# A change to a kernel

A Trainium2 kernel in raw Bass. Each change is traced through the code before it is run; then its result is given, and at the end why.

## The inputs

From the reference program:

~~~python
D_MODEL = 1024
BATCH = 1
SEQ = 256
DEPTH = 2
N_ATTN_HEADS = 8
HEAD_DIM = 64
ATTN_WIDTH = N_ATTN_HEADS * HEAD_DIM
CONV_WIDTH = D_MODEL - ATTN_WIDTH
CONV_GROUPS = 8
MIX_WIDTH = ATTN_WIDTH + CONV_WIDTH
CONV_KERNEL = 31
IDX_HEADS = 8
IDX_DIM = 64
TOPK_KEYS = 256
ROPE_THETA = 500000.0
ROPE_DIM = HEAD_DIM // 4
Q_BLOCK = 128
PEER_HEADS = 8
PEER_KEYS = 128
PEER_EXPERTS = PEER_KEYS * PEER_KEYS
PEER_QDIM = 256
PEER_TOPK = 16
PEER_BLOCK = 128
NORM_EPS = 1e-6
IN_SIZES = (ATTN_WIDTH, ATTN_WIDTH, ATTN_WIDTH, IDX_HEADS * IDX_DIM, IDX_DIM, IDX_HEADS, 2 * CONV_WIDTH)
IN_COLS = 3 * ATTN_WIDTH + IDX_HEADS * IDX_DIM + IDX_DIM + IDX_HEADS + 2 * CONV_WIDTH
kernel_name = "hymba_dsa_conformer_peer_trunk"
F32 = jnp.float32
_drawn_inputs = setup_inputs
def setup_inputs(seed: int = 0) -> dict:
    key = jax.random.key(seed)
    ks = jax.random.split(key, 24)
    n = jax.random.normal
    L, D = DEPTH, D_MODEL
    x = n(ks[0], (BATCH, SEQ, D), F32)
    c = n(ks[1], (BATCH, D), F32)
    positions = jnp.broadcast_to(jnp.arange(SEQ, dtype=jnp.int32)[None, :], (BATCH, SEQ))
    w_ada = n(ks[2], (L, D, 6 * D), F32) * (0.5 * D ** -0.5)
    b_ada = n(ks[3], (L, 6 * D), F32) * 0.02
    w_in = n(ks[4], (L, D, IN_COLS), F32) * D ** -0.5
    q_norm_g = 1.0 + 0.02 * n(ks[5], (L, HEAD_DIM), F32)
    k_norm_g = 1.0 + 0.02 * n(ks[6], (L, HEAD_DIM), F32)
    idx_k_ln_g = 1.0 + 0.02 * n(ks[7], (L, IDX_DIM), F32)
    idx_k_ln_b = 0.02 * n(ks[8], (L, IDX_DIM), F32)
    conv_dw = n(ks[9], (L, CONV_KERNEL, CONV_WIDTH), F32) * CONV_KERNEL ** -0.5
    conv_b = 0.02 * n(ks[10], (L, CONV_WIDTH), F32)
    conv_ln_g = 1.0 + 0.02 * n(ks[11], (L, CONV_WIDTH), F32)
    conv_ln_b = 0.02 * n(ks[12], (L, CONV_WIDTH), F32)
    out_g_attn = 1.0 + 0.02 * n(ks[13], (L, ATTN_WIDTH), F32)
    out_g_conv = 1.0 + 0.02 * n(ks[14], (L, CONV_WIDTH), F32)
    w_out = n(ks[15], (L, MIX_WIDTH, D), F32) * MIX_WIDTH ** -0.5
    peer_wq = n(ks[16], (L, D, PEER_HEADS * PEER_QDIM), F32) * D ** -0.5
    peer_sub_keys = n(ks[17], (L, PEER_HEADS, 2, PEER_KEYS, PEER_QDIM // 2), F32) * (PEER_QDIM // 2) ** -0.5
    peer_u = n(ks[18], (L, PEER_EXPERTS, D), F32) * D ** -0.5
    peer_v = n(ks[19], (L, PEER_EXPERTS, D), F32) * PEER_HEADS ** -0.5
    return {"x": x, "c": c, "positions": positions, "w_ada": w_ada, "b_ada": b_ada,
            "w_in": w_in, "q_norm_g": q_norm_g, "k_norm_g": k_norm_g,
            "idx_k_ln_g": idx_k_ln_g, "idx_k_ln_b": idx_k_ln_b, "conv_dw": conv_dw,
            "conv_b": conv_b, "conv_ln_g": conv_ln_g, "conv_ln_b": conv_ln_b,
            "out_g_attn": out_g_attn, "out_g_conv": out_g_conv, "w_out": w_out,
            "peer_wq": peer_wq, "peer_sub_keys": peer_sub_keys, "peer_u": peer_u,
            "peer_v": peer_v}
def setup_inputs(seed=0):
    import zlib
    import numpy as np
    out = dict(_drawn_inputs(seed))
    spreads = {}
    factors = {'q_norm_g': 6.37,
     'k_norm_g': 6.756,
     'idx_k_ln_g': 2.854,
     'idx_k_ln_b': 3.391,
     'conv_b': 3.435,
     'conv_ln_g': 4.477,
     'conv_ln_b': 4.922,
     'out_g_attn': 5.047,
     'out_g_conv': 4.95}
    for name, (base, spread) in spreads.items():
        noise = np.random.default_rng([zlib.crc32(name.encode()), seed]).standard_normal(out[name].shape)
        drawn = base * np.exp(spread * noise) if base else spread * noise
        out[name] = __import__('jax').numpy.asarray(drawn.astype(out[name].dtype))
    for name, factor in factors.items():
        out[name] = (out[name] * factor).astype(out[name].dtype)
    return out
~~~

## The kernel

This version passes the check below. Parts that the changes do not touch are left out, as marked.

~~~python
from contextlib import ExitStack
import numpy as np
import concourse.bass as bass
from concourse import mybir
F32 = mybir.dt.float32
F32R = mybir.dt.float32r
I32 = mybir.dt.int32
U32 = mybir.dt.uint32
ALU = mybir.AluOpType
ACT = mybir.ActivationFunctionType
AX = mybir.AxisListType
P = 128
# ... lines 13 to 17 left out
RING = 7
WSLOTS = 3
class Chain:
    def __init__(self, eng, step_sem):
        self.eng, self.step_sem, self.count = eng, step_sem, {}
        self.i, self.per, self.start = None, {}, {}
    def lag(self, ins):
        self(ins, wait=False)
        if self.count[self.step_sem] > 1:
            self.eng.wait_ge(self.step_sem, self.count[self.step_sem] - 1)
    def settle(self):
        self.eng.wait_ge(self.step_sem, self.count[self.step_sem])
    def __call__(self, ins, sem=None, wait=True):
# ... lines 31 to 34 left out
        if wait:
            self.eng.wait_ge(s, n if self.i is None else n + self.i * self.per[s])
    def enter(self, i, per):
        self.i, self.per, self.start = i, per, dict(self.count)
    def leave(self, iterations):
        for s, n in self.per.items():
            assert self.count.get(s, 0) - self.start.get(s, 0) == n
            self.count[s] = self.start.get(s, 0) + n * iterations
        self.i = None
def plan(depth):
# ... lines 45 to 114 left out
        job("s", l, 3, 0)
        job("s", l, 3, 1)
        if more:
            ada(ADA_TAIL)
        job("eT", l, 0)
        job("eT", l, 1)
# ... lines 121 to 126 stand in the diff
ADA_TAIL = [(1, b) for b in range(4, 12)]
def trunk(nc, x, c, positions, w_ada, b_ada, w_in, q_norm_g, k_norm_g, idx_k_ln_g, idx_k_ln_b,
          conv_dw, conv_b, conv_ln_g, conv_ln_b, out_g_attn, out_g_conv, w_out, peer_wq,
          peer_sub_keys, peer_u, peer_v, out):
    _, T, D = x.shape
    L = w_ada.shape[0]
    DH = q_norm_g.shape[1]
    TAPS, CW = conv_dw.shape[1:]
# ... lines 135 to 139 left out
    KT = D // P
    CT = CW // P
    HP = peer_sub_keys.shape[1]
    NK = peer_sub_keys.shape[3]
    SEL = min(256, T // 4)
    CU0 = 3 * AW + NI * DH + DH + NI
    assert (T, D, NH, DH, CW, NK, HP) == (256, 1024, 8, 64, 512, 128, 8) and L == 2
    seq = plan(L)
    blocks = [n for kind, n in seq if kind == "block"]
    jobs = [n for kind, n in seq if kind == "job"]
    job_at = {n: i for i, n in enumerate(jobs)}
# ... lines 151 to 160 left out
    scratch = nc.dram_tensor("mod_rows", [L, 6 * D], F32, kind="Internal").ap()
    with ExitStack() as ctx:
        def sb(name, shape, dt=F32):
            return ctx.enter_context(nc.sbuf_tensor(name, shape, dt))
        def sem(name):
            return ctx.enter_context(nc.semaphore(name))
        xs = sb("xs", [P, 2, D])
        h2hi = sb("h2hi", [P, KT, T], F32R)
        h2lo = sb("h2lo", [P, KT, T], F32R)
        u_raw = sb("u_raw", [P, 2, D])
        v_raw = sb("v_raw", [P, 2, D])
        uT_hi = sb("uT_hi", [P, KT, P], F32R)
        uT_lo = sb("uT_lo", [P, KT, P], F32R)
        v_hi = sb("v_hi", [P, 2, D], F32R)
        v_lo = sb("v_lo", [P, 2, D], F32R)
        c_hi = sb("c_hi", [P, 2, T], F32R)
        c_lo = sb("c_lo", [P, 2, T], F32R)
        gel = sb("gel", [P, 2, T])
        ident = sb("ident", [P, P])
# ... lines 180 to 182 left out
        selT = sb("selT", [P, 3, T])
        bias = sb("bias", [P, 2, T])
# ... lines 185 to 191 left out
        ccol = sb("ccol", [P, KT])
        cact = sb("cact", [P, KT])
# ... lines 194 to 203 left out
        arena = sb("arena", [P, P * T])
        gates = arena[:, :].rearrange("p (i t) -> p i t", t=T)
        top = [0]
        def cut(n, at=None):
# ... lines 208 to 210 left out
            assert a + n <= P * T
# ... lines 212 to 221 left out
        hT = cut(KT * T).rearrange("p (k t) -> p k t", k=KT)
# ... lines 223 to 231 left out
        qT = cut(4 * T).rearrange("p (j t) -> p j t", j=4)
        kT = cut(4 * T).rearrange("p (j t) -> p j t", j=4)
        qiT = cut(4 * T).rearrange("p (j t) -> p j t", j=4)
        kiT = cut(T)
# ... lines 236 to 238 left out
        HCW = TAPS - 1 + T
        hc = cut(CT * HCW).rearrange("p (j t) -> p j t", j=CT)
        acc = cut(CT * T).rearrange("p (j t) -> p j t", j=CT)
# ... lines 242 to 253 left out
        qpT = cut(16 * T, CV0).rearrange("p (g t) -> p g t", g=16)
        TK0 = CV0 + 16 * T
# ... lines 256 to 262 left out
        ps = ctx.enter_context(nc.psum_tensor("ps", [P, 8, 512], F32))
        full = [sem(f"bank{b}_full") for b in range(RING)]
        free = [sem(f"bank{b}_free") for b in range(RING)]
# ... lines 266 to 272 left out
        dve_step = sem("dve_step")
# ... lines 274 to 294 left out
        h2lo_done = sem("h2lo_done")
# ... lines 296 to 317 left out
        gexp_done = sem("gexp_done")
        sel_ready = sem("sel_ready")
        selT_ready = sem("selT_ready")
        hot_ready = sem("hot_ready")
        hot2_ready = sem("hot2_ready")
# ... lines 323 to 333 stand in the diff
        gelu_done = sem("gelu_done")
        c_done = sem("c_done")
        y_mm = sem("y_mm")
        x_done = sem("x_done")
        out_stored = sem("out_stored")
        def bank(name):
            n = job_at[name]
            return n % RING, n // RING + 1
        def wait_full(eng, name):
            b, n = bank(name)
            eng.wait_ge(full[b], n)
            return ps[:, b, :]
        cand_start = [at + (a - a0) * nb for at, a0, na, nb in CAND_ROWS for a in range(a0, a0 + na)]
        mod_order = [(n[1], n[2]) for n in blocks if n[0] == "ada"]
# ... lines 348 to 365 stand in the diff
        def stage(m):
            return gel[:, m % 2, 0:P]
        def loads(l, j, k):
# ... lines 369 to 374 stand in the diff
        def gate_batches(eng, batch):
            with eng.Fori(0, NBATCH // 8) as i:
                for k in range(8):
                    batch(i * 8 + k, i * (8 * BT) + k * BT, k)
        block_ctx = ctx.enter_context(nc.Block())
        @block_ctx.sync
        def _(sp):
            sp.dma_start(ccol[:, :], c[0, :].rearrange("(p k) -> p k", k=KT)).then_inc(c_landed, 16)
            sp.dma_start(xs[:, :, :], x[0].rearrange("(a p) d -> p a d", p=P)).then_inc(x_landed, 16)
            def load_block(n):
                name = blocks[n]
                slot = n % WSLOTS
                if n >= WSLOTS:
                    b, k = bank(last_job[blocks[n - WSLOTS]])
                    sp.wait_ge(full[b], k)
                w = wring[:, slot, :].rearrange("p (k n) -> p k n", k=KT)
# ... lines 391 to 393 left out
                if name[0] == "ada":
                    src = w_ada[l].rearrange("(p k) n -> p k n", k=KT)[:, :, name[2] * 512:name[2] * 512 + 512]
                    sp.dma_start(w, src).then_inc(got, 16)
                    sp.dma_start(brow(n), b_ada[l:l + 1, name[2] * 512:name[2] * 512 + 512]).then_inc(got, 16)
# ... lines 398 to 414 left out
                for dst, src in pieces:
                    sp.dma_start(dst, src).then_inc(got, 16)
            n = 0
            for l in range(L):
                while n < len(blocks) and (blocks[n][1] == l or blocks[n][0] == "ada"):
                    if l and n == block_at[("cu1", l)]:
# ... lines 421 to 438 stand in the diff
        @block_ctx.gpsimd
        def _(pool):
            seq_ = Chain(pool, pool_step)
            seq_(pool.memset(ident[:, :], 0.0))
            seq_(pool.affine_select(out=ident[:, :], in_=ident[:, :], compare_op=ALU.not_equal, fill=1.0,
# ... lines 444 to 453 left out
            for i, first in enumerate(cand_start):
                seq_(pool.memset(row_start[:, i:i + 1], float(first)))
# ... lines 456 to 466 left out
            def mod_rows(l, first, last):
                m = mod_order.index((l, last))
                for i in range(2):
                    pool.wait_ge(mod_stored[i], 16 * ((m - i) // 2 + 1))
            def spread(dst, src, landed):
                pool.dma_start(dst, src).then_inc(landed, 16)
            for l in range(L):
                if l:
                    pool.wait_ge(c_done, l * NSTEP)
# ... lines 476 to 495 left out
                seq_(pool.tensor_scalar(o, hc[:, ct, 0:T], cwT[:, ct, 0:1], cwT[:, ct, TAPS:TAPS + 1],
                                        ALU.mult, ALU.add))
                for i in range(1, TAPS):
                    p = tap_tmp[:, i % 2, 0:T]
                    seq_(pool.tensor_scalar(p, hc[:, ct, i:i + T], cwT[:, ct, i:i + 1], None, ALU.mult))
# ... lines 501 to 509 left out
                for t in range(2):
                    wait_full(pool, ("cT", l, t))
                mod_rows(l, 6, 9)
                for i in range(2):
                    spread(modb[:, i, :], scratch[l, (3 + i) * D:(4 + i) * D].partition_broadcast(P), mod2_landed)
                for t in range(2):
# ... lines 516 to 521 stand in the diff
                    g = selT[:, 2, bass.ds(t0, BT)].unsqueeze(2).to_broadcast([P, BT, P])
                    pool.tensor_tensor(hot, hot, g, ALU.mult).then_inc(gated, 1)
                gate_batches(pool, gate_batch)
                mod_rows(l, 10, 11)
                pool.wait_ge(c_done, (l + 1) * NSTEP)
                spread(gmod, scratch[l, 5 * D:6 * D].partition_broadcast(P), gate_landed)
        @block_ctx.tensor
        def _(pe):
# ... lines 530 to 535 left out
            def use_block(*name):
# ... lines 537 to 542 left out
                return wring[:, slot, :].rearrange("p (k n) -> p k n", k=KT)
            def open_job(*name):
                next_is("job", name)
                b, n = bank(name)
                if n > 1:
                    pe.wait_ge(free[b], n - 1)
                return b, ps[:, b, :]
# ... lines 550 to 553 left out
            def ada(layer, blk):
                w = use_block("ada", layer, blk)
                b, o = open_job("ada", layer, blk)
                for k in range(KT + 1):
                    for q in range(4):
                        cols = slice(q * P, (q + 1) * P)
                        if k < KT:
                            lhs, rhs = cact[:, k:k + 1].to_broadcast([P, 32]), w[:, k, cols]
                        else:
                            lhs, rhs = ident[0:1, 0:1].to_broadcast([1, 32]), brow(state["block"])[:, cols]
                        ins = pe.matmul(o[32 * q:32 * q + 32, 0:P], lhs, rhs, start=k == 0, stop=k == KT)
                ins.then_inc(full[b], 1)
            def turn4(name, srcs, width=P):
                b, o = open_job(*name)
                for i, s in enumerate(srcs):
                    n = s.shape[0]
                    ins = pe.transpose(o[:, i * n:(i + 1) * n], s, ident[0:n, 0:n])
                ins.then_inc(full[b], 1)
            def proj(w, name, lhs, width):
                b, o = open_job(*name)
                mm_all(o[:, 0:width], [(lhs[:, k, :], w[:, k, 0:width]) for k in range(KT)]).then_inc(full[b], 1)
# ... lines 575 to 578 left out
            for l in range(L):
# ... lines 580 to 588 left out
                def conv_proj(w, ct):
                    b, o = open_job("cv", l, ct)
                    for s in range(2):
                        col = s * 256 + (ct % 2) * P
                        ins = mm_all(o[:, s * T:(s + 1) * T],
                                     [(w[:, k, col:col + P], hT[:, k, :]) for k in range(KT)])
# ... lines 595 to 638 left out
                def values(n):
# ... lines 640 to 643 left out
                    for i, h in enumerate(heads):
                        for kb in range(nk // P):
                            ins = pe.matmul(ps[:, 7, h * DH:(h + 1) * DH],
# ... lines 647 to 696 left out
                for blk in range(4):
                    w = use_block("wq", l, blk)
                    for s in range(2):
                        b, o = open_job("qp", l, blk, s)
                        for i in range(2):
                            col = (2 * s + i) * P
                            ins = mm_all(o[:, i * T:(i + 1) * T],
                                         [(w[:, k, col:col + P], hT[:, k, :]) for k in range(KT)])
                        ins.then_inc(full[b], 1)
                    if l == 0:
                        for a in ADA_MID[blk]:
                            ada(*a)
                    if blk:
                        subkeys(blk - 1)
                subkeys(3)
# ... lines 712 to 717 stand in the diff
                    for i in range(3):
                        ins = pe.transpose(o[:, i * P:(i + 1) * P], seln[:, t, i, :, :].rearrange("p h k -> p (h k)"),
                                           ident[:, :])
                    ins.then_inc(full[b], 1)
                last_jobs = jobs[:job_at[("eT", l, 1)] + 1][-RING:]
                for name in last_jobs:
                    b, n = bank(name)
                    pe.wait_ge(free[b], n)
                if l == 0:
                    pe.sem_inc(gate_mm, 4)
                def gate_batch(n, t0, k):
# ... lines 729 to 734 stand in the diff
                                        start=True, stop=True)
                    ins.then_inc(gate_mm, 1)
                gate_batches(pe, gate_batch)
                def turn(j, k):
                    pe.wait_ge(u_landed[k % 2], loads(l, j, k))
                    for q in range(2):
                        for i in range(4):
                            d = 4 * q + i
                            ins = pe.transpose(ps[:, q, i * P:(i + 1) * P], u_raw[:, k % 2, d * P:(d + 1) * P],
                                               ident[:, :])
                        ins.then_inc(uT_turned, 1)
                def activations(j, k):
                    jj = j + l * NSTEP
                    pe.wait_ge(uThi_done, jj * 2 + 2)
                    pe.wait_ge(uTlo_done, jj * 2 + 2)
                    o = ps[:, 2 + k % 2, 0:T]
                    for d in range(KT):
                        pe.matmul(o, uT_hi[:, d, :], h2hi[:, d, :], start=d == 0, stop=False)
                        pe.matmul(o, uT_hi[:, d, :], h2lo[:, d, :], start=False, stop=False)
                        ins = pe.matmul(o, uT_lo[:, d, :], h2hi[:, d, :], start=False, stop=d == KT - 1)
                    ins.then_inc(act_mm, 1)
                def outputs(j, k):
                    jj = j + l * NSTEP
                    pe.wait_ge(c_done, jj + 1)
                    pe.wait_ge(vlo_done, jj + 1)
                    s = k % 2
                    for t in range(2):
                        for q in range(2):
                            o = ps[:, 4 + 2 * t + q, :]
                            ts, qs = slice(t * P, (t + 1) * P), slice(q * 512, (q + 1) * 512)
                            pe.matmul(o, c_hi[:, s, ts], v_hi[:, s, qs], start=k == 0, stop=False)
                            pe.matmul(o, c_hi[:, s, ts], v_lo[:, s, qs], start=False, stop=False)
                            ins = pe.matmul(o, c_lo[:, s, ts], v_hi[:, s, qs], start=False, stop=k == NSTEP - 1)
# ... lines 768 to 781 stand in the diff
        def _(act):
            seq_ = Chain(act, act_step)
            def take(name, fn, signal=None, wait=False):
                o = wait_full(act, name)
                b, _ = bank(name)
                ins = fn(o)
                ins.then_inc(free[b], 1)
            n_mod = [0]
            def ada(layer, blk):
# ... lines 791 to 794 left out
                b, n = bank(name)
                if m >= 2:
                    act.wait_ge(mod_stored[m % 2], 16 * (m // 2))
                act.copy(stage(m), o[:, 0:P]).then_inc(free[b], 1)
                act.wait_ge(free[b], n)
# ... lines 800 to 808 left out
            for l in range(L):
                def evac(name, dst, sem_done, scale=None, src=None):
                    o = wait_full(act, name)
                    b, n = bank(name)
                    s = o if src is None else src(o)
                    ins = act.copy(dst, s) if scale is None else act.mul(dst, s, scale)
                    ins.then_inc(free[b], 1)
                    act.wait_ge(free[b], n)
                    act.sem_inc(sem_done, 1)
                def four(o):
                    return o.rearrange("p (k t) -> p k t", k=4)
                evac(("wT", l), cwT[:, :, :].rearrange("p j t -> p (j t)"), cw_ready,
                     src=lambda o: o[:, 0:CT * (TAPS + 1)])
                for t in range(2):
                    for q in range(2):
                        evac(("hT", l, t, q), hT[:, 4 * q:4 * q + 4, t * P:(t + 1) * P], hT_ready, src=four)
                def sigmoid(n, ct):
# ... lines 826 to 828 left out
                    act.activation(sig[:, n % 2, :], o[:, T:2 * T], ACT.Sigmoid).then_inc(sig_ready, 1)
# ... lines 830 to 833 left out
                for t in range(2):
                    o = wait_full(act, ("ki", l, t))
                    seq_(act.mul(wis[:, t, :], o[:, DH:DH + NI], float(NI) ** -0.5), wait=False)
                    evac(("ki", l, t), pjh[:, t, 32, :], proj_ready, src=lambda o: o[:, 0:DH])
# ... lines 838 to 840 left out
                for t in range(2):
                    evac(("iT", l, t), qiT[:, :, t * P:(t + 1) * P], idxT_ready, src=four)
                evac(("kiT", l), kiT, idxT_ready, src=lambda o: o[:, 0:T])
                for n in range(6):
                    name = ("dot", l, n)
                    o = wait_full(act, name)
                    b, k = bank(name)
                    if n >= 2:
                        act.wait_ge(relu_used, 6 * l + n - 1)
                    act.activation(relu[:, n % 2, :], o, ACT.Relu, scale=float(DH) ** -0.5).then_inc(free[b], 1)
                    act.wait_ge(free[b], k)
                    act.sem_inc(relu_ready, 1)
                for t in range(2):
                    evac(("qT", l, t), qT[:, :, t * P:(t + 1) * P], qkT_ready, src=four)
                    evac(("kT", l, t), kT[:, :, t * P:(t + 1) * P], qkT_ready, src=four)
# ... lines 856 to 858 left out
                def take_mixed(t):
                    for q in range(2):
                        evac(("mT", l, t, q), hT[:, 4 * q:4 * q + 4, t * P:(t + 1) * P], mixedT_ready, src=four)
                def take_h2(t):
                    for q in range(2):
                        o = wait_full(act, ("h2T", l, t, q))
                        act.copy(h2hi[:, 4 * q:4 * q + 4, t * P:(t + 1) * P], four(o)).then_inc(act_hi, 1)
                        act.wait_ge(act_hi, 4 * l + 2 * t + q + 1)
                        evac(("h2T", l, t, q), hT[:, 4 * q:4 * q + 4, t * P:(t + 1) * P], h2T_ready, src=four)
                for n in range(6):
# ... lines 869 to 877 left out
                    act.sem_inc(exp_ready, 1)
# ... lines 879 to 899 left out
                        for a in ADA_MID[blk]:
                            ada(*a)
                    if blk:
                        scores(blk - 1)
                scores(3)
# ... lines 905 to 910 stand in the diff
                    act.activation(g, g, ACT.Exp).then_inc(gexp_done, 1)
                    evac(("eT", l, t), selT[:, :, t * P:(t + 1) * P], selT_ready,
                         src=lambda o: o[:, 0:3 * P].rearrange("p (a t) -> p a t", a=3))
                if l == 0:
# ... lines 915 to 922 stand in the diff
                    for q in range(2):
# ... lines 924 to 936 stand in the diff
                    if l or k >= 2:
                        act.wait_ge(c_done, jj - 1)
                    act.activation(gel[:, k % 2, :], ps[:, 2 + k % 2, 0:T], ACT.Gelu).then_inc(gelu_done, 1)
# ... lines 940 to 946 stand in the diff
            asked = [0]
            def rsqrt(last):
                seq_(last, rsqrt_asked, wait=False)
                asked[0] += 1
                dve.wait_ge(rsqrt_done, asked[0])
            def take(name):
                return wait_full(dve, name)
            def give(ins, name):
                b, n = bank(name)
                ins.then_inc(free[b], 1)
                dve.wait_ge(free[b], n)
            tt, ts, stt = dve.tensor_tensor, dve.tensor_scalar, dve.scalar_tensor_tensor
# ... lines 959 to 961 left out
            for s in range(2):
                for t in range(2):
                    seq_(ts(rope[:, s, t, :], invf[:, :], posf[:, t:t + 1], None, ALU.mult))
# ... lines 965 to 967 left out
            for s in range(2):
                seq_(ts(ropek[:, s], rope[:, s], 1.0 / (2 * np.pi), 0.25 * s, ALU.mult, ALU.add))
# ... lines 970 to 973 left out
            for cst in (C1, C2, C3):
                seq_(stt(af, kf, -cst, af, ALU.mult, ALU.add))
# ... lines 976 to 978 left out
            def rms_stats(src, t, width, junk=None):
                return dve.tensor_tensor_reduce(out=hb[:, t, 0:width] if junk is None else junk, in0=src, in1=src,
                                                scale=1.0 / width, scalar=NORM_EPS, op0=ALU.mult, op1=ALU.add,
                                                accum_out=rs[:, t:t + 1])
            def modulated(l, mod, ready, landed):
# ... lines 984 to 987 left out
                for t in range(2):
                    seq_(stt(hb[:, t, :], xs[:, t, :], rs[:, t:t + 1], mod[:, 1, :], ALU.mult, ALU.mult))
                    seq_(tt(hb[:, t, :], hb[:, t, :], mod[:, 0, :], ALU.add), ready)
            def rotate(t, h0, nh):
# ... lines 992 to 996 left out
                seq_(tt(pc, v, spread(1), ALU.mult))
                seq_(tt(pn, v, spread(0), ALU.mult))
                seq_(tt(v[:, :, 0, :], pc[:, :, 0, :], pn[:, :, 1, :], ALU.subtract))
                return tt(v[:, :, 1, :], pc[:, :, 1, :], pn[:, :, 0, :], ALU.add)
            def tap(ct, i):
                o = acc[:, ct, :]
                if i == 0:
                    return ts(o, hc[:, ct, 0:T], cwT[:, ct, 0:1], cwT[:, ct, TAPS:TAPS + 1], ALU.mult, ALU.add)
                return stt(o, hc[:, ct, i:i + T], cwT[:, ct, i:i + 1], o, ALU.mult, ALU.add)
# ... lines 1006 to 1012 left out
            def index_scores(l, t):
                nk = P * (t + 1)
                sv = score[:, t, 0:nk]
                first = True
                for n, (tile, heads, _) in enumerate(DOTS):
# ... lines 1018 to 1020 left out
                    for i, h in enumerate(heads):
                        r = relu[:, n % 2, i * nk:(i + 1) * nk]
                        last = relu_used if h == heads[-1] else None
                        if first:
                            seq_(ts(sv, r, wis[:, t, h:h + 1], 0.0, ALU.mult, ALU.add), last)
                            first = False
                        else:
                            seq_(stt(sv, r, wis[:, t, h:h + 1], sv, ALU.mult, ALU.add), last)
                seq_(tt(score[:, t, nk - P:nk], score[:, t, nk - P:nk], tri[:, :], ALU.add))
            def select():
# ... lines 1031 to 1038 left out
                for t in range(2):
                    nk = P * (t + 1)
                    seq_.lag(ts(bias[:, t, 0:nk], ab[t][0], 0.5 * TAKEN, NEG, ALU.is_gt, ALU.mult))
# ... lines 1042 to 1045 left out
            for l in range(L):
                modulated(l, moda, h_ready, mod1_landed)
                def glu(n):
# ... lines 1049 to 1053 left out
                    dve.sem_inc(glu_done, 1)
# ... lines 1055 to 1142 left out
                def add_branch(t):
                    if t == 0:
                        dve.wait_ge(gate_landed, 16 * (2 * l + 1))
                    for blk in range(2):
# ... lines 1147 to 1149 left out
                        give(tt(xtmp[:, blk, :], o, gmod[:, cols], ALU.mult), name)
                        seq_(tt(xs[:, t, cols], xs[:, t, cols], xtmp[:, blk, :], ALU.add))
                def second_norm(t):
# ... lines 1153 to 1155 left out
                    rsqrt(dve.tensor_tensor_reduce(out=hb[:, t, :], in0=xs[:, t, :], in1=xs[:, t, :],
                                                   scale=1.0 / D, scalar=NORM_EPS, op0=ALU.mult, op1=ALU.add,
                                                   accum_out=rs[:, 0:1]))
                    seq_(stt(hb[:, t, :], xs[:, t, :], rs[:, 0:1], modb[:, 1, :], ALU.mult, ALU.mult))
                    seq_(tt(hb[:, t, :], hb[:, t, :], modb[:, 0, :], ALU.add), h2_ready)
# ... lines 1161 to 1170 left out
                for t in range(2):
                    for q in range(2):
                        dve.wait_ge(h2T_ready, 4 * l + 2 * t + q + 1)
                        a = (slice(None), slice(4 * q, 4 * q + 4), slice(t * P, (t + 1) * P))
                        seq_(tt(h2lo[a], hT[a], h2hi[a].bitcast(F32), ALU.subtract), h2lo_done)
# ... lines 1176 to 1187 left out
                for blk in range(4):
                    for t in range(2):
# ... lines 1190 to 1198 left out
                        for at, a0, na, nb in CAND_ROWS:
                            for h in range(2):
                                seq_.lag(tt(cd[:, h, at:at + na * nb].rearrange("p (a b) -> p a b", b=nb),
# ... lines 1202 to 1206 left out
                for t in range(2):
                    if l:
                        wait_full(dve, ("eT", l - 1, t))
                    seq_(tt(seln[:, t, 2], topv[:, t], topv[:, t, :, 0:1].to_broadcast([P, HP, 16]), ALU.subtract),
                         gexp_in)
                for t in range(2):
# ... lines 1213 to 1217 left out
                    seq_(stt(code.rearrange(heads, h=HP), i1f[:, t, 0], float(NCAND),
                             row_start[:, :].unsqueeze(1).to_broadcast([P, HP, 16]), ALU.mult, ALU.add))
                    c3, s3 = code.rearrange(heads, h=HP), code_step.rearrange(heads, h=HP)
                    seq_.lag(dve.tensor_copy(s3[:, :, 0], c3[:, :, 0]))
                    seq_.lag(tt(s3[:, :, 1:16], c3[:, :, 1:16], c3[:, :, 0:15], ALU.subtract))
                    seq_(dve.tensor_copy(pf, posu[:, t].rearrange("p h k -> p (h k)")))
                    seq_(tt(e, pf.unsqueeze(2).to_broadcast([P, 128, 16]),
                            row_start[:, :].unsqueeze(1).to_broadcast([P, 128, 16]), ALU.is_ge))
                    seq_(tt(e4, e4, s3.unsqueeze(2).to_broadcast([P, HP, 16, 16]), ALU.mult))
# ... lines 1227 to 1230 left out
                    seq_.lag(tt(pf, pf, start, ALU.subtract))
                    seq_.lag(tt(code, code, start, ALU.subtract))
                    seq_.settle()
                    seq_.lag(ts(seln[:, t, 0, :, :].rearrange("p h k -> p (h k)"), code, 1.0 / NCAND, None, ALU.mult))
                    seq_.lag(tt(e, pf.unsqueeze(2).to_broadcast([P, 128, 16]),
                                iota[:, 0:16].unsqueeze(1).to_broadcast([P, 128, 16]), ALU.is_equal))
                    seq_.settle()
                    seq_(tt(e4, e4, i1f[:, t, 1].unsqueeze(2).to_broadcast([P, HP, 16, 16]), ALU.mult))
                    seq_(dve.tensor_reduce(seln[:, t, 1, :, :].rearrange("p h k -> p (h k)"), e, AX.X, ALU.add))
                for t in range(2):
                    g = seln[:, t, 2]
                    dve.wait_ge(gexp_done, 2 * l + t + 1)
                    seq_(dve.tensor_reduce(rs[:, 0:HP], g, AX.X, ALU.add))
                    seq_(dve.reciprocal(rs[:, 8:16], rs[:, 0:HP]))
# ... lines 1245 to 1251 stand in the diff
                        ins = tt(hot_rows(k)[:, r], ramp, e, ALU.is_equal)
                        if r == 0:
# ... lines 1254 to 1260 stand in the diff
                        dve.wait_ge(uThi_done, jj * 2 + (q + 1))
# ... lines 1262 to 1281 stand in the diff
                    for q in range(2):
                        cols = slice(q * 512, q * 512 + 512)
                        gy = gel[:, :, :].rearrange("p a n -> p (a n)")
                        seq_(tt(gy, ps[:, 4 + 2 * t + q, :], gmod[:, cols], ALU.mult))
                        seq_(tt(xs[:, t, cols], xs[:, t, cols], gy, ALU.add), x_done if q else None)
# ... lines 1287 to 1306 left out
~~~

## The check

Each version is built for the chip and then run in the instruction-level simulator with its race detector on. The run must end, and the outputs must be finite and agree with the reference within bounds. A version can fail by a data race, a semaphore race, a deadlock, NaN or inf, wrong values, a read of memory that it has not written, or a refusal by the build. The simulator fills memory that was never written with NaN and refuses most reads of bytes that still belong to an earlier tile. The race detector takes semaphore waits and drains, with what follows from them, as order. Queue order serves between TensorE's matmuls and transposes, except in the row-tile case below; on another engine it does not order a compute instruction's write after an earlier compute instruction's read, whatever the distance. It also counts as data races, when nothing orders them, two engines on one PSUM bank and 32-partition quadrant, reads included; two matmuls from different row tiles of one tiling mode into one bank and quadrant; and two Pool instructions in which different Q7 cores both read or both write the same 16 partitions, the cores being counted from each operand's start partition. A wait on an engine's compute instruction covers its earlier compute instructions. Most reads of SBUF or PSUM bytes last written under another tensor's name are refused, padding included.

## Change 1, to the kernel above

~~~diff
--- before.py
+++ after.py
@@ -121,6 +121,7 @@
     return seq
 CAND_ROWS = [(0, 0, 1, 16), (16, 1, 3, 8), (40, 4, 4, 4), (56, 8, 8, 1)]
 NCAND = 64
+EARLY = (0, 20)
 LOGITS_AHEAD = [[1], [2], [3], [4, 5], [], []]
 ADA_ATTENTION = [[(0, 4), (0, 5)], [(0, 6), (0, 7)], [(0, 8)], [(0, 9)], [], []]
 ADA_MID = [[(0, 10)], [(0, 11), (1, 0)], [(1, 1), (1, 2)], [(1, 3)]]
@@ -323,11 +324,13 @@
         gated = sem("gated")
         gate_mm = sem("gate_mm")
         gate_stored = sem("gate_stored")
+        gate_scaled = sem("gate_scaled")
         u_landed = [sem(f"u_landed{s}") for s in range(2)]
         v_landed = [sem(f"v_landed{s}") for s in range(2)]
         uT_turned = sem("uT_turned")
         uThi_done = sem("uThi_done")
         uTlo_done = sem("uTlo_done")
+        uT_copied = sem("uT_copied")
         vhi_done = sem("vhi_done")
         vlo_done = sem("vlo_done")
         act_mm = sem("act_mm")
@@ -348,18 +351,24 @@
         BT = 4
         NBATCH = T // BT
         NSTEP = NK
-        def expert_steps(eng, chain, per, step):
-            step(0, 0)
-            step(1, 1)
-            with eng.Fori(0, (NSTEP - 4) // 4) as i:
+        def tile_steps(eng, chain, per, step, first, last):
+            step(first, first)
+            step(first + 1, first + 1)
+            with eng.Fori(0, (last - first - 4) // 4) as i:
                 if chain is not None:
                     chain.enter(i, per)
                 for u in range(4):
-                    step(i * 4 + (2 + u), 2 + u)
+                    step(i * 4 + (first + 2 + u), first + 2 + u)
                 if chain is not None:
-                    chain.leave((NSTEP - 4) // 4)
-            step(NSTEP - 2, NSTEP - 2)
-            step(NSTEP - 1, NSTEP - 1)
+                    chain.leave((last - first - 4) // 4)
+            step(last - 2, last - 2)
+            step(last - 1, last - 1)
+        def early_steps(eng, l, step):
+            with eng.Fori(0, EARLY[l] // 4 - 1) as i:
+                for u in range(4):
+                    step(i * 4 + u, u)
+            for k in range(EARLY[l] - 4, EARLY[l]):
+                step(k, k)
         def brow(n):
             s = n % WSLOTS
             return v_raw[0:1, s // 2, (s % 2) * 512:(s % 2) * 512 + 512]
@@ -369,6 +378,10 @@
             if isinstance(j, int):
                 return 16 * ((l * NSTEP + j) // 2 + 1)
             return (j - k % 2) * 8 + 16 * (l * NSTEP // 2 + 1)
+        scaled_before = [NBATCH * sum(e > 0 for e in EARLY[:l]) for l in range(L)]
+        early_before = [sum(EARLY[:l]) for l in range(L)]
+        def early_uT(buf, k, q):
+            return buf[:, k % 2, q * 512:q * 512 + 512]
         def hot_rows(k):
             raw = (u_raw, v_raw)[k % 4 // 2]
             return raw[:, k % 2, :].rearrange("p (r t i) -> p r t i", r=2, t=BT)
@@ -421,18 +434,28 @@
                         sp.wait_ge(c_done, l * NSTEP)
                     load_block(n)
                     n += 1
-                sp.wait_ge(gate_mm, (l + 1) * NBATCH + 4)
-                def load_experts(j, k):
-                    jj = j + l * NSTEP
-                    if k >= 2:
-                        sp.wait_ge(uT_turned, jj * 2 - 2)
+                def load_u(j, k):
+                    if l or k >= 2:
+                        sp.wait_ge(uT_turned, (j + l * NSTEP) * 2 - 2)
                     sp.dma_start(u_raw[:, k % 2, :],
                                  peer_u[l, bass.ds(j * P, P), :]).then_inc(u_landed[k % 2], 16)
-                    if k >= 2:
-                        sp.wait_ge(vlo_done, jj - 1)
+                def load_v(j, k):
+                    if l or k >= 2:
+                        sp.wait_ge(vlo_done, j + (l * NSTEP - 1))
                     sp.dma_start(v_raw[:, k % 2, :],
                                  peer_v[l, bass.ds(j * P, P), :]).then_inc(v_landed[k % 2], 16)
-                expert_steps(sp, None, None, load_experts)
+                def load_experts(j, k):
+                    if k != early or not early:
+                        load_u(j, k)
+                    load_v(j, k)
+                early = EARLY[l]
+                if early:
+                    early_steps(sp, l, load_u)
+                sp.wait_ge(gate_mm, (l + 1) * NBATCH + 4)
+                if early:
+                    load_u(early, early)
+                    tile_steps(sp, None, None, load_v, 0, early)
+                tile_steps(sp, None, None, load_experts, early, NSTEP)
             sp.wait_ge(x_done, 2 * L)
             sp.dma_start(out[0].rearrange("(a p) d -> p a d", p=P), xs[:, :, :]).then_inc(out_stored, 16)
             sp.wait_ge(out_stored, 16)
@@ -516,6 +539,15 @@
                     rsqrt(1)
                 for t in range(2):
                     rsqrt(1)
+                def early_lo(j, k):
+                    jj = j + l * NSTEP
+                    for q in range(2):
+                        pool.wait_ge(uT_copied, j * 2 + (2 * early_before[l] + q + 1))
+                        pool.tensor_tensor(early_uT(v_lo, k, q), early_uT(v_raw, k, q),
+                                           early_uT(v_hi, k, q).bitcast(F32),
+                                           ALU.subtract).then_inc(uTlo_done, 1)
+                if EARLY[l]:
+                    early_steps(pool, l, early_lo)
                 def gate_batch(n, t0, k):
                     pool.wait_ge(hot_ready, n + (l * NBATCH + 1))
                     hot = hot_rows(k)[:, 0]
@@ -712,6 +744,43 @@
                 if l == 0:
                     for a in ADA_TAIL:
                         ada(*a)
+                if EARLY[l]:
+                    def ring_consumed(name):
+                        for m in jobs[:job_at[name] + 1][-RING:]:
+                            b, n = bank(m)
+                            pe.wait_ge(free[b], n)
+                    def early_turn(j, k):
+                        pe.wait_ge(u_landed[k % 2], loads(l, j, k))
+                        for q in range(2):
+                            for i in range(4):
+                                d = 4 * q + i
+                                ins = pe.transpose(ps[:, 2 * (k % 2) + q, i * P:(i + 1) * P],
+                                                   u_raw[:, k % 2, d * P:(d + 1) * P], ident[:, :])
+                            ins.then_inc(uT_turned, 1)
+                    def early_activations(j, k):
+                        jj = j + l * NSTEP
+                        pe.wait_ge(gelu_done, jj - 1)
+                        o = ps[:, 4 + k % 2, 0:T]
+                        for q in range(2):
+                            pe.wait_ge(uTlo_done, jj * 2 + (q + 1))
+                            hi = early_uT(v_hi, k, q).rearrange("p (d e) -> p d e", e=P)
+                            lo = early_uT(v_lo, k, q).rearrange("p (d e) -> p d e", e=P)
+                            for i in range(4):
+                                d = 4 * q + i
+                                pe.matmul(o, hi[:, i], h2hi[:, d, :], start=d == 0, stop=False)
+                                pe.matmul(o, hi[:, i], h2lo[:, d, :], start=False, stop=False)
+                                ins = pe.matmul(o, lo[:, i], h2hi[:, d, :], start=False, stop=d == KT - 1)
+                        ins.then_inc(act_mm, 1)
+                    ring_consumed(("s", l, 3, 1))
+                    pe.wait_ge(h2lo_done, 4 * (l + 1))
+                    early_turn(0, 0)
+                    early_turn(1, 1)
+                    def early_step(j, k):
+                        early_activations(j, k)
+                        if k < EARLY[l] - 2:
+                            early_turn(j + 2, k + 2)
+                    early_steps(pe, l, early_step)
+                    pe.wait_ge(gelu_done, l * NSTEP + EARLY[l])
                 for t in range(2):
                     pe.wait_ge(sel_ready, 2 * l + t + 1)
                     b, o = open_job("eT", l, t)
@@ -729,6 +798,8 @@
                     pe.wait_ge(gated, n + (l * NBATCH + 1))
                     pe.wait_ge(hot2_ready, n + (l * NBATCH + 1))
                     pe.wait_ge(gate_stored, n + (l * NBATCH + 1))
+                    if EARLY[l]:
+                        pe.wait_ge(gate_scaled, n + (scaled_before[l] + 1))
                     hot = hot_rows(k)
                     for t in range(BT):
                         ins = pe.matmul(ps[:, k % 4, t * P:(t + 1) * P], hot[:, 1, t, :], hot[:, 0, t, :],
@@ -768,14 +839,22 @@
                     ins.then_inc(y_mm, 1)
                 pe.wait_ge(h2lo_done, 4 * (l + 1))
                 pe.wait_ge(gate_stored, NBATCH * (l + 1) + 4)
-                turn(0, 0)
+                early = EARLY[l]
+                if early:
+                    pe.wait_ge(gate_scaled, scaled_before[l] + NBATCH + 4)
+                turn(early, early)
                 def step(j, k):
                     activations(j, k)
                     if k < NSTEP - 1:
                         turn(j + 1, k + 1)
                     if k > 0:
                         outputs(j - 1, k - 1)
-                expert_steps(pe, None, None, step)
+                def early_outputs(j, k):
+                    if k < early - 1:
+                        outputs(j, k)
+                if early:
+                    tile_steps(pe, None, None, early_outputs, 0, early)
+                tile_steps(pe, None, None, step, early, NSTEP)
                 outputs(NSTEP - 1, NSTEP - 1)
             assert done[0] == len(seq)
         @block_ctx.scalar
@@ -905,6 +984,24 @@
                 if l == 0:
                     for a in ADA_TAIL:
                         ada(*a)
+                if EARLY[l]:
+                    def early_split(j, k):
+                        for q in range(2):
+                            act.wait_ge(uT_turned, (j + l * NSTEP) * 2 + (q + 1))
+                            src = ps[:, 2 * (k % 2) + q, :]
+                            act.copy(early_uT(v_hi, k, q), src).then_inc(uThi_done, 1)
+                            act.copy(early_uT(v_raw, k, q), src).then_inc(uT_copied, 1)
+                    act.wait_ge(y_mm, l * NSTEP)
+                    early_split(0, 0)
+                    early_split(1, 1)
+                    def early_step(j, k):
+                        act.wait_ge(act_mm, j + (l * NSTEP + 1))
+                        row = gates[:, j, :] if isinstance(j, int) else \
+                            gates[:, bass.ds(j, 1), :].rearrange("p a t -> p (a t)")
+                        act.activation(row, ps[:, 4 + k % 2, 0:T], ACT.Gelu).then_inc(gelu_done, 1)
+                        if k < EARLY[l] - 2:
+                            early_split(j + 2, k + 2)
+                    early_steps(act, l, early_step)
                 for t in range(2):
                     act.wait_ge(gexp_in, 2 * l + t + 1)
                     g = seln[:, t, 2, :, :].rearrange("p h k -> p (h k)")
@@ -915,8 +1012,9 @@
                     act.sem_inc(gate_stored, 4)
                 def gate_batch(n, t0, k):
                     act.wait_ge(gate_mm, n + (l * NBATCH + 5))
-                    src = ps[:, k % 4, :].rearrange("p (t i) -> p t i", i=P)
-                    act.copy(gates[:, :, bass.ds(t0, BT)].rearrange("p i t -> p t i"), src).then_inc(gate_stored, 1)
+                    src = ps[:, k % 4, :].rearrange("p (t i) -> p t i", i=P)[:, :, EARLY[l]:P]
+                    act.copy(gates[:, EARLY[l]:P, bass.ds(t0, BT)].rearrange("p i t -> p t i"),
+                             src).then_inc(gate_stored, 1)
                 gate_batches(act, gate_batch)
                 def split_uT(j, k):
                     jj = j + l * NSTEP
@@ -924,13 +1022,15 @@
                         act.wait_ge(uT_turned, jj * 2 + (q + 1))
                         act.copy(uT_hi[:, 4 * q:4 * q + 4, :].rearrange("p k e -> p (k e)"),
                                  ps[:, q, :]).then_inc(uThi_done, 1)
-                split_uT(0, 0)
+                split_uT(EARLY[l], EARLY[l])
+                def split_v(j, k):
+                    act.wait_ge(v_landed[k % 2], loads(l, j, k))
+                    if l or k >= 2:
+                        act.wait_ge(y_mm, j + (l * NSTEP - 1))
+                    act.copy(v_hi[:, k % 2, :], v_raw[:, k % 2, :]).then_inc(vhi_done, 1)
                 def step(j, k):
                     jj = j + l * NSTEP
-                    act.wait_ge(v_landed[k % 2], loads(l, j, k))
-                    if l or k >= 2:
-                        act.wait_ge(y_mm, jj - 1)
-                    act.copy(v_hi[:, k % 2, :], v_raw[:, k % 2, :]).then_inc(vhi_done, 1)
+                    split_v(j, k)
                     act.wait_ge(act_mm, jj + 1)
                     if k < NSTEP - 1:
                         split_uT(j + 1, k + 1)
@@ -940,7 +1040,9 @@
                 if l == 0:
                     for i in range(2):
                         act.wait_ge(mod_stored[i], 16 * (len(mod_order) // 2))
-                expert_steps(act, None, None, step)
+                if EARLY[l]:
+                    tile_steps(act, None, None, split_v, 0, EARLY[l])
+                tile_steps(act, None, None, step, EARLY[l], NSTEP)
         @block_ctx.vector
         def _(dve):
             seq_ = Chain(dve, dve_step)
@@ -1245,7 +1347,7 @@
                     seq_(tt(g, g, rs[:, 8:16].unsqueeze(2).to_broadcast([P, HP, 16]), ALU.mult), sel_ready)
                 dve.wait_ge(selT_ready, 2 * (l + 1))
                 ramp = iota[:, :].unsqueeze(1).to_broadcast([P, BT, P])
-                def gate_batch(n, t0, k):
+                def hot_batch(n, t0, k):
                     dve.wait_ge(gate_mm, n + (l * NBATCH + 1))
                     for r in range(2):
                         e = selT[:, r, bass.ds(t0, BT)].unsqueeze(2).to_broadcast([P, BT, P])
@@ -1254,7 +1356,28 @@
                             ins.then_inc(hot_ready, 1)
                         else:
                             ins.then_inc(hot2_ready, 1)
-                gate_batches(dve, gate_batch)
+                def scale_batch(n, t0, k):
+                    dve.wait_ge(gate_mm, n + (l * NBATCH + 5))
+                    a = gates[:, 0:EARLY[l], bass.ds(t0, BT)].rearrange("p i t -> p t i")
+                    g = ps[:, k % 4, :].rearrange("p (t i) -> p t i", i=P)[:, :, 0:EARLY[l]]
+                    tt(a, a, g, ALU.mult).then_inc(gate_scaled, 1)
+                if EARLY[l]:
+                    if not scaled_before[l]:
+                        dve.sem_inc(gate_scaled, 4)
+                    dve.wait_ge(gelu_done, l * NSTEP + EARLY[l])
+                    hot_batch(0, 0, 0)
+                    hot_batch(1, BT, 1)
+                    with dve.Fori(0, NBATCH // 8 - 1) as i:
+                        for k in range(8):
+                            hot_batch(i * 8 + (k + 2), i * (8 * BT) + (k + 2) * BT, k + 2)
+                            scale_batch(i * 8 + k, i * (8 * BT) + k * BT, k)
+                    for k in range(NBATCH - 8, NBATCH):
+                        if k + 2 < NBATCH:
+                            hot_batch(k + 2, (k + 2) * BT, k + 2)
+                        scale_batch(k, k * BT, k)
+                    dve.wait_ge(gate_scaled, scaled_before[l] + NBATCH + 4)
+                else:
+                    gate_batches(dve, hot_batch)
                 def split_uT(j, k):
                     jj = j + l * NSTEP
                     for q in range(2):
@@ -1262,20 +1385,32 @@
                         hi = uT_hi[:, 4 * q:4 * q + 4, :].rearrange("p k e -> p (k e)")
                         lo = uT_lo[:, 4 * q:4 * q + 4, :].rearrange("p k e -> p (k e)")
                         tt(lo, ps[:, q, :], hi.bitcast(F32), ALU.subtract).then_inc(uTlo_done, 1)
-                split_uT(0, 0)
+                split_uT(EARLY[l], EARLY[l])
+                def split_v(j, k):
+                    s = k % 2
+                    dve.wait_ge(vhi_done, j + (l * NSTEP + 1))
+                    tt(v_lo[:, s, :], v_raw[:, s, :], v_hi[:, s, :].bitcast(F32), ALU.subtract).then_inc(vlo_done, 1)
+                def gate_row(j):
+                    return gates[:, j, :] if isinstance(j, int) else \
+                        gates[:, bass.ds(j, 1), :].rearrange("p a t -> p (a t)")
+                def early_step(j, k):
+                    s = k % 2
+                    split_v(j, k)
+                    seq_(dve.tensor_copy(c_hi[:, s, :], gate_row(j)))
+                    tt(c_lo[:, s, :], gate_row(j), c_hi[:, s, :].bitcast(F32), ALU.subtract).then_inc(c_done, 1)
                 def step(j, k):
                     jj = j + l * NSTEP
                     s = k % 2
-                    dve.wait_ge(vhi_done, jj + 1)
-                    tt(v_lo[:, s, :], v_raw[:, s, :], v_hi[:, s, :].bitcast(F32), ALU.subtract).then_inc(vlo_done, 1)
+                    split_v(j, k)
                     if k < NSTEP - 1:
                         split_uT(j + 1, k + 1)
                     dve.wait_ge(gelu_done, jj + 1)
-                    seq_(tt(gel[:, s, :], gel[:, s, :], gates[:, j, :] if isinstance(j, int)
-                            else gates[:, bass.ds(j, 1), :].rearrange("p a t -> p (a t)"), ALU.mult))
+                    seq_(tt(gel[:, s, :], gel[:, s, :], gate_row(j), ALU.mult))
                     seq_(dve.tensor_copy(c_hi[:, s, :], gel[:, s, :]))
                     tt(c_lo[:, s, :], gel[:, s, :], c_hi[:, s, :].bitcast(F32), ALU.subtract).then_inc(c_done, 1)
-                expert_steps(dve, seq_, {dve_step: 8}, step)
+                if EARLY[l]:
+                    tile_steps(dve, seq_, {dve_step: 4}, early_step, 0, EARLY[l])
+                tile_steps(dve, seq_, {dve_step: 8}, step, EARLY[l], NSTEP)
                 dve.wait_ge(y_mm, NSTEP * (l + 1))
                 dve.wait_ge(gate_landed, 32 * (l + 1))
                 for t in range(2):
~~~

### Trace

1. Hunks in order.
- `EARLY = (0, 20)`: layer 1 gets 20 early expert tiles. New semaphores `gate_scaled`, `uT_copied`.
- `tile_steps(first, last)` replaces `expert_steps`; `early_steps` is new.
- `scaled_before = [0, 0]`, `early_before = [0, 0]`; `early_uT` is a 512-column half of a slot of `v_hi`, `v_raw` or `v_lo`.
- SP: `load_u` and `load_v` are split; early u loads move above `sp.wait_ge(gate_mm, ...)`.
- Pool: `early_lo` writes `v_lo` from `v_raw` and `v_hi`, and increments `uTlo_done`.
- PE: `early_turn` into banks 0-3, `early_activations` into banks 4-5; waits on `gate_scaled`; `early_outputs`.
- ACT: `early_split` copies banks 0-3 into `v_hi` and `v_raw`; Gelu into `gates[:, 0:20, :]`; the gate copy narrows to rows 20-127; `split_v`.
- DVE: `hot_batch`, `scale_batch` (banks 0-3, `gates` rows 0-19), `split_v`, `early_step`.

2. Loop counts. `tile_steps(0, 128)` matches the old loop. `(0, 20)`: 0, 1, four trips over 2-17, then 18, 19. `(20, 128)`: 20, 21, 26 trips over 22-125, then 126, 127. In-loop k keeps the parity of j, and `k == 0` occurs only at j = 0. `early_steps`: four trips over 0-15, then 16-19; `k < 18` holds in the loop, so `early_turn(j + 2)` reaches tile 19 and stops. Chain counts: one `seq_` per `early_step` gives 4 per trip, two per `step` give 8. Both asserts hold.

3. Totals in layer 1. `uT_turned`, `uThi_done`, `uTlo_done` go 256 → 296 in the early phase; `turn(20, 20)` gives 297-298, and `split_uT(20)` waits for 148·2+1 = 297. `act_mm` and `gelu_done` go 128 → 148. `uT_copied` reaches 40, matching Pool's `j * 2 + q + 1`. `loads(1, 20, 20)` = 16·75, the eleventh layer-1 load on slot 0 after 64 in layer 0. Counts agree.

4. Early u loads. `load_u(0, 0)` at l = 1 waits `uT_turned >= 254`: tile 126's transposes, the last readers of slot 0. j = 1 waits 256. j = 2 waits 258, which is `early_turn(0)`. `load_u(20, 20)` follows `gate_mm >= 132`, so the hot rows in `u_raw` are consumed. DVE's `hot_batch(0)` writes `u_raw` after `gelu_done >= 148`, which follows every early transpose and load. Other layer-1 users of `u_raw` would sit in lines left out.

5. `early_split` writes. `act.wait_ge(y_mm, 128)` covers layer-0 matmul reads of `v_hi` and `v_lo`, and through `vlo_done` DVE's reads of `v_raw`. `brow` also lives in `v_raw`, but `ada` runs only under `l == 0` or `more`. In step j, ACT waits `act_mm >= 129 + j` before `early_split(j + 2)` rewrites slot k%2. That matmul group waited `uTlo_done` for tile j, so Pool's reads are covered too. Pool rewrites `v_lo` after `uT_copied` for tile j+2, which follows the same wait. Pool reads `v_hi` on `uT_copied`, a later ACT compute instruction, and a wait on an engine's compute instruction covers its earlier compute ones. Pool's three operands are SBUF, start at partition 0 and are float32 or float32r; consecutive instructions give each Q7 core its own 16 partitions. Whether the builder takes a float32r output on Pool cannot be decided from the printed lines.

6. Early PSUM. `ring_consumed(("s", 1, 3, 1))` waits `free` on all seven ring banks before banks 0-5 are touched. `early_turn(j + 2)` rewrites banks 2(k%2)+q after `early_activations(j)` waited `uTlo_done` → `uT_copied` → both ACT reads of those banks. Bank 4+k%2 is rewritten after `gelu_done >= jj - 1`: at j = 2 that is 129, the Gelu of tile 0. `pe.wait_ge(gelu_done, 148)` precedes the `eT` jobs. This phase is ordered.

7. Early Gelu into `arena`. Rows 0-19 are columns 0-5119 of `arena`, where `cut` places the weight ring `wring`. `wring` is the first cut; its last readers are the `qp` matmuls, covered by `ring_consumed`. The offsets of `CV0` and the top-k buffers, which DVE uses at that time, are in lines left out, so overlap is not judged.

8. Gate phase, readers of bank k%4. PE's batch n writes all 512 columns of `ps[:, k % 4, :]` on 128 partitions and increments `gate_mm` once; at l = 1 batch n brings it to 69 + n. ACT: `act.wait_ge(gate_mm, n + (l * NBATCH + 5))`, then `act.copy` from `ps[:, k % 4, :]`, columns 20-127 of each t. DVE: `dve.wait_ge(gate_mm, n + (l * NBATCH + 5))`, then `tt(a, a, g, ALU.mult)` with g columns 0-19 of each t of the same bank. Does anything separate the two reads?
- n = 0: both wait for 69, both read bank 0. Before `scale_batch(0)` DVE waits only `gelu_done >= 148` and `gate_mm >= 65, 66, 67, 69`. `gate_mm = 69` follows PE's wait `gate_stored >= 65`, a layer-0 copy. ACT's copy for batch 0 is increment 69 of `gate_stored`.
- ACT's `gate_batch` waits on `gate_mm` alone, never on `gate_scaled`. DVE's `scale_batch` never waits on `gate_stored`.
- n = 30: both wait for 99, bank 2; PE's batch 30 waited `gate_stored >= 95` and `gate_scaled >= 31`, both batch 26. n = 63: both wait for 132, bank 3.
So each batch has an ACT read and a DVE read of one bank, all four quadrants, with no order between them. The Trainium skill, PSUM — Partial Sum Buffer, states that two engines on one bank and quadrant collide, read against read and at disjoint columns included. The check counts this pairing as a data race. It is first met at layer 1, batch 0, bank 0.

9. Is the gate phase live? DVE order: hot 0, 1, 2, scale 0, hot 3, scale 1. `hot_batch(n + 2)` needs `gate_mm >= 67 + n`, PE batch n−2. PE batch n needs `gate_scaled >= n + 1`; with the 4 preset that is scale n−4. No cycle. The tail k = 56-63 issues hot 58-63 after the loop's hot 2-57. `gate_scaled` ends at 68, as both final waits ask.

10. Early outputs on DVE. `early_step(2, 2)` writes `c_hi[:, 0]` after `split_v` waits `vhi_done >= 131`; ACT's `split_v(2)` waited `y_mm >= 129`, which is `outputs(0)`. That orders the write after PE's read. `early_outputs` runs tiles 0-18, and `step(20)` runs `outputs(19)`.

11. Main loop entry. `turn(20)` waits `gate_stored >= 132` and `gate_scaled >= 68` before banks 0-1 are rewritten. ACT's Gelu at j = 20 waits `c_done >= 147`, delivered by `early_step(18)`. `load_v(0)` follows `gate_mm >= 132`, which covers Pool's early reads and the hot rows. No further fault appears.

12. Weighing. Layer 0 behaves as before, and the early phase closes in steps 4-6, with the arena offsets unseen. Counts agree and no deadlock forms. Step 8 is missing an order on every schedule: ACT's copy and DVE's multiply read the same PSUM bank after the same `gate_mm` value. The forecast is a data race, reported at the first gate batch of layer 1 on bank 0.

Verdict before the run: it fails with a data race (chance of passing: 5 in 100).

### Result

The version failed with a data race.

~~~text
PsumBankConflict: PSUM bank conflict (core 0): DVE READ(ps) and the earlier Activation READ(ps) both use PSUM bank 0, partitions 0-31, and nothing orders them: the earlier instruction is Activation instruction #915 and engine DVE is only synchronized with Activation instructions through #914.
Prior Instruction I-6174 : ACT TensorCopy out=[dt.float32@arena_set:R[Activation_tmp_6181][[32768, 128], [1, 4], [256, 108]]] in=[dt.float32@ps_set+20:[[4096, 128], [128, 4], [1, 108]]]  update:S[gate_stored]++1
Current Instruction I-9520 : DVE TensorTensor out=[dt.float32@arena_set:R[DVE_tmp_9523][[32768, 128], [1, 4], [256, 20]]] in=[dt.float32@arena_set:R[DVE_tmp_9523][[32768, 128], [1, 4], [256, 20]], dt.float32@ps_set:[[4096, 128], [128, 4], [1, 20]]] op=AluOpType.mult  update:S[gate_scaled]++1
~~~

## Trying a fix

Step 8 found this: Activation's `gate_stored` copy and DVE's `gate_scaled` multiply read bank 0 unordered. DVE knows Activation only through #914; the copy is #915. A DVE wait for that batch's `gate_stored` count, n + (l * NBATCH + 5), supplies the order in both loop and tail.

~~~diff
--- before.py
+++ after.py
@@ -1359,4 +1359,5 @@
                 def scale_batch(n, t0, k):
                     dve.wait_ge(gate_mm, n + (l * NBATCH + 5))
+                    dve.wait_ge(gate_stored, n + (l * NBATCH + 5))
                     a = gates[:, 0:EARLY[l], bass.ds(t0, BT)].rearrange("p i t -> p t i")
                     g = ps[:, k % 4, :].rearrange("p (t i) -> p t i", i=P)[:, :, 0:EARLY[l]]
~~~

Copy n of layer 1 brings `gate_stored` to 69 + n, so each multiply now follows its copy. The copy waits only for `gate_mm`; tensor batch n waits for multiply n - 4, so no cycle forms. The next write to the bank still waits for both readers, and the last wait is for 132, which is reached. The remaining risk is a later fault in the tile 20 hand-over, or wrong values, that this race hid. Passing is likely. Chance of passing: 87 in 100.

The patched version passed the check.

The run confirms that the one added wait clears the reported race and that the tile 20 hand-over and the values pass (no chip was run). It cures the fault: multiply n of layer 1 now starts after copy n has finished. Given up is the overlap of those two reads within one batch; multiply n may still run beside copy n + 1, which reads another bank. The printed lines show no other place to mend.

## Why change 1 failed

The rule is in the message and in the Trainium skill, PSUM — Partial Sum Buffer: two engines on one bank and quadrant collide, read against read and at disjoint columns included.

Before the change, the ACT copy was the only printed reader of that bank in the gate phase, so the matmul's semaphore was enough for it.

By that page a chip would be harmed when the reads overlap: status 1004 and mostly wrong read data (not run).

The trace in hindsight. Step 8 decided it: it set the two `gate_mm` waits side by side and applied the bank and quadrant rule to reads at disjoint columns. Its counts 69, 95, 31, 99 and 132 recompute.

In step 8, "waits only" is too narrow: DVE also runs `dve.wait_ge(selT_ready, 2 * (l + 1))` first. That covers ACT's `eT` copies, which precede ACT's layer-1 gate copies, so the finding stands.

Steps 4 and 7 left open other users of `u_raw` and the `arena` offsets, and step 5 the float32r output on Pool. The build accepted that output, and the patched version keeps all these lines and passes, so the check raises nothing there.

To carry over. When a change splits the evacuation of one PSUM bank between ScalarE and VectorE, check that the two accesses are ordered wherever they share a 32-partition quadrant, for example by one reader's wait on the other's completion semaphore, directly or through a third engine; both waiting on the matmul's semaphore alone leaves them unordered, even at disjoint columns of the same quadrant.
